# A change to a kernel

A Trainium2 kernel in raw Bass. Each change is traced through the code before it is run; then its result is given, and at the end why.

## The inputs

From the reference program:

~~~python
D_MODEL = 1024
BATCH = 1
SEQ = 1024
DEPTH = 2
DEC_BATCH = 8
DEC_SEQ = 4
PAST_LEN = 8192
PAGE_SIZE = 128
N_EVEN = (DEPTH + 1) // 2
N_ODD = DEPTH // 2
MLA_HEADS = 8
MLA_NOPE = 64
MLA_ROPE = 32
MLA_V = 64
MLA_Q_LORA = 384
MLA_KV_LORA = 256
MLA_WIDTH = MLA_HEADS * MLA_V
MLA_SCALE = (MLA_NOPE + MLA_ROPE) ** -0.5
ROPE_THETA = 10000.0
S5_GROUPS = 32
S5_GROUP_CH = 16
S5_STATE = 64
S5_WIDTH = S5_GROUPS * S5_GROUP_CH
NSA_HEADS = 16
NSA_KV_GROUPS = 2
NSA_REP = NSA_HEADS // NSA_KV_GROUPS
NSA_HEAD_DIM = 64
NSA_WIDTH = NSA_HEADS * NSA_HEAD_DIM
NSA_KV_WIDTH = NSA_KV_GROUPS * NSA_HEAD_DIM
NSA_BLOCK = 64
NSA_TOPK = 16
NSA_WINDOW = 512
NSA_QCHUNK = 64
NSA_SCALE = NSA_HEAD_DIM ** -0.5
FORCED_BONUS = float(NSA_REP + 1)
Q_BLOCK = 128
EPS = 1e-6
EVEN_SIZES = (MLA_Q_LORA, MLA_KV_LORA, MLA_ROPE, MLA_WIDTH, S5_WIDTH, S5_WIDTH)
EVEN_IN = sum(EVEN_SIZES)
ODD_SIZES = (NSA_WIDTH,) + (NSA_KV_WIDTH,) * 6 + (3 * NSA_HEADS, NSA_WIDTH)
ODD_IN = sum(ODD_SIZES)
~~~

The reference program's inputs, by name, type and shape:

~~~text
x_prompt: float32 [1, 1024, 1024]
x_sample: float32 [8, 4, 1024]
cache_mla: float32 [1, 640, 128, 288]
state_s5: float32 [1, 8, 32, 64, 2]
cache_nsa_kv: float32 [1, 640, 128, 4, 2, 64]
state_nsa_win: float32 [1, 8, 512, 2, 2, 64]
page_table: int32 [8, 64]
norm_even: float32 [1, 1024]
w_in_even: float32 [1, 1024, 2208]
mla_g_q: float32 [1, 384]
mla_g_kv: float32 [1, 256]
mla_w_uq: float32 [1, 384, 8, 96]
mla_w_uk: float32 [1, 256, 8, 64]
mla_w_uv: float32 [1, 256, 8, 64]
s5_lambda_re: float32 [1, 32, 64]
s5_lambda_im: float32 [1, 32, 64]
s5_log_dt: float32 [1, 32]
s5_b_re: float32 [1, 32, 64, 16]
s5_b_im: float32 [1, 32, 64, 16]
s5_c_re: float32 [1, 32, 16, 64]
s5_c_im: float32 [1, 32, 16, 64]
s5_d: float32 [1, 32, 16]
s5_w_glu: float32 [1, 512, 512]
s5_b_glu: float32 [1, 512]
w_out_even: float32 [1, 1024, 1024]
norm_odd: float32 [1, 1024]
w_in_odd: float32 [1, 1024, 2864]
nsa_pe_k: float32 [1, 64, 64]
nsa_pe_v: float32 [1, 64, 64]
nsa_phi1_k: float32 [1, 4096, 64]
nsa_phi2_k: float32 [1, 64, 64]
nsa_phi1_v: float32 [1, 4096, 64]
nsa_phi2_v: float32 [1, 64, 64]
w_out_odd: float32 [1, 1024, 1024]
norm_final: float32 [1024]
~~~

## The kernel

This version passes the check below. Parts that the changes do not touch are left out, as marked.

~~~python
from contextlib import ExitStack
import numpy as np
import concourse.bass as bass
import concourse.mybir as mybir
F32 = mybir.dt.float32
I32 = mybir.dt.int32
ALU = mybir.AluOpType
ACT = mybir.ActivationFunctionType
AX = mybir.AxisListType.X
ds = bass.ds
P = 128
D_MODEL, SEQ, DB, DT = 1024, 1024, 8, 4
NS = DB * DT
NTOK = SEQ + NS
NTILE = SEQ // P
KD = D_MODEL // P
PAST, PAGE = 8192, 128
NPAGE = PAST // PAGE
# ... lines 19 to 21 left out
MH, NOPE, ROPE, MV = 8, 64, 32, 64
QL, KVL = 384, 256
ROW = KVL + ROPE
QD = NOPE + ROPE
# ... lines 26 to 37 left out
KVW = NG * HD
# ... lines 39 to 45 left out
        self.engine, self.sem, self.n = engine, sem, 0
# ... lines 47 to 62 left out
        block = ctx.enter_context(nc.Block())
        @block.sync
        def _(sp):
            sp.dma_start(c["ident"][:], a["c_ident"]).then_inc(s_load, 16)
            sp.dma_start(c["causal"][:], a["c_causal"]).then_inc(s_load, 16)
            sp.dma_start(c["winlow"][:], a["c_winlow"]).then_inc(s_load, 16)
            sp.dma_start(c["pages"][:], a["page_table"].rearrange("b p -> (b p)").unsqueeze(0)).then_inc(s_load, 16)
            sp.wait_ge(s_load, 64)
class TilePrep:
    def __init__(self, nc, c, S, x, h, hT, st, g):
        self.nc, self.c, self.S, self.x, self.h, self.hT, self.st, self.g = nc, c, S, x, h, hT, st, g
# ... lines 74 to 76 left out
        nc, S, st = self.nc, self.S, self.st
# ... lines 78 to 82 left out
        nc, S, st = self.nc, self.S, self.st
# ... lines 84 to 90 left out
        nc, S = self.nc, self.S
        pe.wait_ge(S["rs"], 2)
        for k in range(KD):
            t = nc.tensor.transpose(self.c["bank"][:, k // 4, (k % 4) * n:(k % 4 + 1) * n], self.h[:n, k * P:(k + 1) * P], self.c["ident"][:n, :n])
        t.then_inc(S["T"], 1)
    def turned(self, dve, n):
        nc, S = self.nc, self.S
        dve.wait_ge(S["T"], 1)
        for b in range(2):
            nc.vector.tensor_tensor(self.hT[:, 4 * b:4 * b + 4, :n], self.c["bank"][:, b, :4 * n].rearrange("p (k t) -> p k t", k=4),
                                    self.g[:, 4 * b:4 * b + 4].unsqueeze(2).broadcast_to((P, 4, n)), ALU.mult).then_inc(S["hT"], 1)
    def alone(self, n, src):
        nc, S = self.nc, self.S
        with nc.Block() as block:
            @block.sync
            def _(sp):
                self.load(sp, n, src)
            @block.scalar
            def _(act):
                self.squares(act, n)
            @block.tensor
            def _(pe):
                self.turn(pe, n)
            @block.vector
            def _(dve):
                self.norm(dve, n)
                self.turned(dve, n)
        next_iteration(nc, S.values())
def even_projection(nc, a, d, c, act_t):
    zaT, zbT, cqT, ckvT, krT = (act_t[k] for k in ("zaT", "zbT", "cqT", "ckvT", "krT"))
    bank = c["bank"]
# ... lines 122 to 124 left out
    tiles = [(i, P, i * P) for i in range(NTILE)] + [(NTILE, NS, SEQ)]
    groups = [tiles[3 * x:3 * x + 3] for x in range(3)]
    widths = [sum(n for _, n, _ in tl) for tl in groups]
    with ExitStack() as ctx:
        ctx.callback(nc.all_engine_barrier)
        def sb(name, shape):
            return ctx.enter_context(nc.sbuf_tensor(name, shape, F32))
# ... lines 132 to 150 left out
        S = {n: cleared(nc, ctx, "ev_s_" + n) for n in ["ss", "ms", "sd", "h", "tok", "lowc", "ss2", "ms2", "sd2", "cqn", "rows", "us", "dv"]}
# ... lines 152 to 155 left out
        order = []
# ... lines 157 to 172 left out
        with nc.Block() as block:
# ... lines 174 to 241 left out
            def _(pe):
                ident = c["ident"]
# ... lines 244 to 271 left out
                    nc.tensor.transpose(bank[:QD, f, 3 * n:4 * n], rows[:n, i % NL, ROW - QD:ROW], ident[:n, :n]).then_inc(ST["tr"], 1)
# ... lines 273 to 361 left out
                    V.tensor_copy(krT[NOPE:QD, tok0:tok0 + n], bank[NOPE:QD, f, 3 * n:4 * n]).then_inc(ST["evD"], 1)
                    f = turns.full(dve, ST, ("kv", i))
                    V.tensor_copy(ckvT[:, :, tok0:tok0 + n], bank[:, f, :2 * n].rearrange("p (k t) -> p k t", k=2)).then_inc(ST["evD"], 1)
# ... lines 365 to 371 left out
                    V.tensor_copy(uS[:, e, :, :np_ // CH], bank[:, f, :np_].rearrange("p (k j) -> p j k", j=CH)).then_inc(SF["evD"], 1)
# ... lines 373 to 397 left out
def attention(nc, c, block, S, buf, units, qT, kdim):
    bank = c["bank"]
# ... lines 400 to 428 left out
                t = nc.tensor.transpose(pT_ps[:, b * P:(b + 1) * P], p[:, u % 2, b * P:(b + 1) * P], c["ident"][:])
# ... lines 430 to 451 left out
    def _(act):
        for u in range(n):
            act.wait_ge(S["mx"], u + 1)
            if u >= 2:
                act.wait_ge(S["tr"], u - 1)
                act.wait_ge(S["rd"], u - 1)
            nc.scalar.activation(p[:, u % 2, :width(u)], scores_ps(u)[:, :width(u)], ACT.Exp, bias=nmax[:, u % 2:u % 2 + 1],
                                 accum_out=den[:, u % 2:u % 2 + 1]).then_inc(S["exp"], 1)
            if ("act", u) in side:
                side["act", u](act)
    @block.vector
    def _(dve):
        link = Chain(dve, S["dv"])
        def maximum(u):
# ... lines 466 to 468 left out
            nc.vector.tensor_reduce(nmax[:, u % 2:u % 2 + 1], scores_ps(u)[:, :width(u)], AX, ALU.max, negate=True).then_inc(S["mx"], 1)
        def turned(u):
            dve.wait_ge(S["exp"], u + 1)
# ... lines 472 to 475 left out
            if u >= 2:
                dve.wait_ge(S["pv"], u - 1)
            nc.vector.tensor_copy(pT[:, u % 2, :width(u)], pT_ps[:, :width(u)]).then_inc(S["pT"], 1)
        def out(u):
            dve.wait_ge(S["pv"], u + 1)
# ... lines 481 to 495 left out
def mla_prompt(nc, a, d, c, act_t):
    cqT, ckvT, krT, oa, qlat, qrope = (act_t[k] for k in ("cqT", "ckvT", "krT", "oa", "qlat", "qrope"))
    bank = c["bank"]
    with ExitStack() as ctx:
        ctx.callback(nc.all_engine_barrier)
        def sb(name, shape):
            return ctx.enter_context(nc.sbuf_tensor(name, shape, F32))
# ... lines 503 to 513 left out
        S = {n: cleared(nc, ctx, "mp_s_" + n) for n in ["tab", "w", "pre", "ev"] + ATT_SEMS}
        half = ROPE // 2
        with nc.Block() as block:
            @block.sync
            def _(sp):
                sp.dma_start(cosT[NOPE:QD], a["c_rope_cosT"]).then_inc(S["tab"], 16)
                sp.dma_start(sinT[NOPE:QD], a["c_rope_sinT"]).then_inc(S["tab"], 16)
                sp.wait_ge(S["tab"], 32)
        with nc.Fori(0, MH) as h:
            with nc.Block() as block:
                @block.sync
                def _(sp):
                    uq = a["mla_w_uq"][0].rearrange("(k p) h e -> p k h e", p=P)
                    sp.dma_start(wq[:, :, 0:QD], uq[:, :, ds(h, 1), :].rearrange("p k h e -> p k (h e)")).then_inc(S["w"], 16)
                    for lo, src in ((QD, NOPE + half), (QD + half, NOPE)):
                        sp.dma_start(wq[:, :, lo:lo + half], uq[:, :, ds(h, 1), src:src + half].rearrange("p k h e -> p k (h e)")).then_inc(S["w"], 16)
                    for dst, src in ((wk, a["mla_w_uk"]), (wv, a["mla_w_uv"])):
                        sp.dma_start(dst[:], src[0].rearrange("(k p) h e -> p k h e", p=P)[:, :, ds(h, 1), :].rearrange("p k h e -> p k (h e)")).then_inc(S["w"], 16)
# ... lines 532 to 544 left out
                        t = nc.tensor.transpose(bank[:NOPE, 7, k * P:(k + 1) * P], wk[:, k, :], c["ident"][:])
# ... lines 546 to 555 left out
                def dve_before(dve, link):
                    for j, (t0, n) in enumerate(parts):
# ... lines 558 to 563 left out
                        nc.vector.tensor_tensor(qT[NOPE:QD, t0:t0 + n], rt[NOPE:QD, 0, :n], rt[NOPE:QD, 1, :n], ALU.add).then_inc(S["ev"], 1)
# ... lines 565 to 567 left out
                    nc.vector.tensor_copy(wkT[:].rearrange("p k e -> p (k e)"), bank[:NOPE, 7, 0:2 * P]).then_inc(S["ev"], 1)
                    for j in range(2):
                        dve.wait_ge(S["pre"], 5 + j)
                        nc.vector.tensor_copy(krT[:NOPE, j * 512:(j + 1) * 512], bank[:NOPE, 2 * j, :]).then_inc(S["qk"], 1)
                    dve.wait_ge(S["pre"], 7)
                    link(nc.vector.tensor_copy(qlat[:, :, ds(h, 1), :].rearrange("p k h t -> p k (h t)"), bank[:, 4, 0:2 * NS].rearrange("p (k t) -> p k t", k=2)))
                    nc.vector.tensor_copy(qrope[NOPE:QD, ds(h, 1), :].rearrange("p h t -> p (h t)"), qT[NOPE:QD, SEQ:NTOK]).then_inc(S["qk"], 1)
# ... lines 575 to 583 left out
class Ring:
    def __init__(self, order, size=4, base=0):
        self.size, self.base = size, base
        self.names = [name for name, _ in order]
        self.place = {name: n for n, name in enumerate(self.names)}
        counts = {"D": 0, "A": 0}
        self.emptied = []
        for _, by in order:
            counts[by] += 1
            self.emptied.append((by, counts[by]))
        self.at = 0
    def fill(self, pe, S, name):
        n = self.place[name]
        assert n == self.at
        self.at += 1
        if n >= self.size:
            by, count = self.emptied[n - self.size]
            pe.wait_ge(S["ev" + by], count)
        return self.base + n % self.size
    def full(self, eng, S, name):
        n = self.place[name]
        eng.wait_ge(S["tr"], n + 1)
        return self.base + n % self.size
    def wait_emptied(self, eng, S, name):
        by, count = self.emptied[self.place[name]]
        eng.wait_ge(S["ev" + by], count)
def mla_sample(nc, a, d, c, act_t):
    ckvT, krT, oa, qlat, qrope = (act_t[k] for k in ("ckvT", "krT", "oa", "qlat", "qrope"))
    bank = c["bank"]
    NQ = MH * DT
    GP = 4
    NSG = NPAGE // (4 * GP)
    NN = DB * NSG
    AHEAD = 2
    with ExitStack() as ctx:
        ctx.callback(nc.all_engine_barrier)
        def sb(name, shape):
# ... lines 621 to 632 stand in the diff
        pnT = sb("ms_pnT", [DT, NQ])
        nm = sb("ms_nm", [P, 2, NSG])
        nmn = sb("ms_nmn", [NQ, 1])
        gd = sb("ms_gd", [P, 2, NSG])
        gdn = sb("ms_gdn", [NQ, 1])
        cm = sb("ms_cm", [P, 1])
        row = sb("ms_row", [1, NQ])
        row4 = sb("ms_row4", [1, 4, NQ])
        nM = sb("ms_nM", [P, 1])
        one = sb("ms_one", [1, 1])
        w = sb("ms_w2", [P, NSG])
        wd = sb("ms_wd", [P, NSG])
        oc = sb("ms_oc", [P, KVL + 1])
        rd = sb("ms_rd", [NQ, 1])
        ol = sb("ms_ol", [NQ, KVL])
        olT = sb("ms_olT", [P, 2, MH, DB, DT])
        sel = sb("ms_sel", [P, NQ])
# ... lines 650 to 656 stand in the diff
        def has(b):
            return 0 <= b < DB
        def inside(m):
            return 0 <= m < NN
        steps = range(-2, NN + 4)
# ... lines 662 to 668 stand in the diff
                pair_fills(2 * m + 2)
            if h == 0 and has(b - 1):
                order.append((("nM", b - 1), "D"))
            if inside(m - 1):
                order.append((("pT", m - 1), "A"))
            if h == 1 and has(b):
                order.append((("pn", b), "D"))
            if inside(m + 1):
                pair_fills(2 * m + 3)
            if h == 3 and has(b + 1):
                order.append((("new", b + 1), "D"))
            if h == 3 and has(b):
                order.append((("row", b), "D"))
# ... lines 682 to 686 left out
        ring = Ring(order)
# ... lines 688 to 690 left out
        def fetch(eng, m, g, pages):
            for j, page in enumerate(pages):
                eng.dma_start(pg[:, 4 * GP * (m % NSG) + GP * g + j, :], a["cache_mla"][0, ds(page, 1)].rearrange("a p r -> (a p) r")).then_inc(s_group[4 * (m % NSG) + g], 16)
# ... lines 694 to 696 left out
        with nc.Block() as block:
            @block.sync
            def _(sp):
                def new_rows(b):
                    if b >= 2:
                        sp.wait_ge(S["pv"], NSG * (b - 2) + 1)
                    sp.dma_start(new[:, b % 2, :], a["o_mla_rows_sample"][0, b]).then_inc(S[f"new{b % 2}"], 16)
                for m in range(NN):
                    b, h = divmod(m, NSG)
                    pages = numbers(SP, b * NPAGE + 3 * GP * h, 3 * GP)
                    if m >= NSG:
                        sp.wait_ge(S["pv"], m - NSG + 1)
# ... lines 709 to 719 left out
            def _(pe):
                def turn(r):
                    m, half = divmod(r, 2)
                    for g in range(2):
                        slot = 4 * (m % NSG) + 2 * half + g
                        pe.wait_ge(s_group[slot], 16 * GP * (m // NSG + 1))
                        for k in range(2):
                            f = ring.fill(pe, S, (f"k{k}", r, g))
# ... lines 728 to 753 stand in the diff
                    f = ring.fill(pe, S, ("new", b))
                    o = bank[:NQ, f, 0:DT]
                    for k in range(2):
                        nc.tensor.matmul(o, q[:, b % 2, k, :], ckvT[:, k, SEQ + b * DT:SEQ + (b + 1) * DT], start=k == 0, stop=False)
                    nc.tensor.matmul(o, qr[:QD, b % 2, :], knew[:QD, b % 2, :], start=False, stop=True).then_inc(S["tr"], 1)
                def new_turn(b):
                    pe.wait_ge(S["en"], b + 1)
                    f = ring.fill(pe, S, ("pn", b))
                    nc.tensor.transpose(bank[:DT, f, 0:NQ], sn[:], c["ident"][:NQ, :NQ]).then_inc(S["tr"], 1)
                def probs(m):
                    pe.wait_ge(S["exp"], m + 1)
                    f = ring.fill(pe, S, ("pT", m))
                    for j in range(GP):
                        t = nc.tensor.transpose(bank[:, f, j * P:(j + 1) * P], p[:, m % 2, j * P:(j + 1) * P], c["ident"][:])
                    t.then_inc(S["tr"], 1)
                def values(m):
                    b, h = divmod(m, NSG)
                    ring.wait_emptied(pe, S, ("pT", m))
                    if h == 0:
                        if b >= 1:
                            pe.wait_ge(S["oc"], b)
# ... lines 775 to 781 left out
                    t.then_inc(S["pv"], 1)
                def tail_row(b):
                    pe.wait_ge(S["cm"], b + 1)
                    f = ring.fill(pe, S, ("row", b))
                    nc.tensor.transpose(bank[:1, f, 0:P], cm[:], c["ident"][:]).then_inc(S["tr"], 1)
                def tail_spread(b):
                    pe.wait_ge(S["wx"], b + 1)
                    f = ring.fill(pe, S, ("nM", b))
                    nc.tensor.matmul(bank[:, f, 0:1], row4[:].rearrange("p j r -> p (j r)"), one[:], start=True, stop=True).then_inc(S["tr"], 1)
                def tail_sum(b):
                    pe.wait_ge(S["oc"], b + 1)
                    f = ring.fill(pe, S, ("osum", b))
                    nc.tensor.matmul(bank[:NQ, f, 0:KVL + 1], sel[:], oc[:], start=True, stop=True).then_inc(S["tr"], 1)
# ... lines 795 to 798 left out
                        t = nc.tensor.transpose(bank[:, f, k * NQ:(k + 1) * NQ], ol[:, k * P:(k + 1) * P], c["ident"][:NQ, :NQ])
# ... lines 800 to 824 left out
                        tail_turn(b - 1)
                pe.wait_ge(s_v, 32)
                ring.wait_emptied(pe, S, ("olT", DB - 1))
                f = ring.fill(pe, S, "oa")
                for h in range(MH):
                    for k in range(2):
# ... lines 831 to 836 stand in the diff
                def late(m):
                    nonlocal pages
                    b, h = divmod(m, NSG)
                    if h == 0:
                        pages = numbers(AC, b * NPAGE + 3 * GP * NSG, GP * NSG)
                    if m >= NSG:
                        act.wait_ge(S["pv"], m - NSG + 1)
                    fetch(act, m, 3, pages[GP * h:GP * (h + 1)])
                def latents(r):
                    for g in range(2):
                        f = ring.full(act, S, ("k1", r, g))
# ... lines 848 to 856 stand in the diff
                    if m >= 2:
                        act.wait_ge(S["tr"], ring.place["pT", m - 2] + 1)
                    nc.scalar.activation(p[:, m % 2, :], bank[:, 4 + m % 2, :], ACT.Exp, bias=nm[:, b % 2, h:h + 1], accum_out=gd[:, b % 2, h:h + 1]).then_inc(S["exp"], 1)
                    if h == 0:
                        nc.scalar.activation(sn[:], sn[:], ACT.Exp, bias=nm[:NQ, b % 2, 0:1], accum_out=gdn[:]).then_inc(S["en"], 1)
                def probs(m):
                    f = ring.full(act, S, ("pT", m))
                    if m >= 2:
                        act.wait_ge(S["pv"], m - 1)
                    nc.scalar.activation(pT[:, m % 2, :], bank[:, f, :], ACT.Copy).then_inc(S["evA"], 1)
                def weights(b):
                    ring.wait_emptied(act, S, ("nM", b))
                    nc.scalar.activation(w[:], nm[:, b % 2, :], ACT.Exp, bias=nM[:], scale=-1.0).then_inc(S["ww"], 1)
                for m in range(AHEAD):
                    late(m)
                for m in steps:
                    b, h = divmod(m, NSG)
# ... lines 874 to 886 left out
            def _(dve):
                link = Chain(dve, S["dv"])
                V = nc.vector
                def latents(r):
                    for g in range(2):
                        f = ring.full(dve, S, ("k0", r, g))
# ... lines 893 to 905 stand in the diff
                    V.tensor_tensor(sn[:], bank[:NQ, f, 0:DT], mask[:], ALU.add).then_inc(S["evD"], 1)
                    ring.wait_emptied(dve, S, ("new", b))
                    link(V.tensor_reduce(nmn[:], sn[:], AX, ALU.max, negate=True))
                def new_turned(b):
                    f = ring.full(dve, S, ("pn", b))
                    V.tensor_copy(pnT[:], bank[:DT, f, 0:NQ]).then_inc(S["evD"], 1)
                def maximum(m):
                    b, h = divmod(m, NSG)
                    dve.wait_ge(S["sc"], m + 1)
                    t = V.tensor_reduce(nm[:, b % 2, h:h + 1], bank[:, 4 + m % 2, :], AX, ALU.max, negate=True)
                    if h == 0:
                        link(t)
                        t = V.tensor_tensor(nm[:NQ, b % 2, 0:1], nm[:NQ, b % 2, 0:1], nmn[:], ALU.min)
                    t.then_inc(S["mx"], 1)
                    if h == NSG - 1:
                        dve.wait_ge(S["mx"], m + 1)
                        V.tensor_reduce(cm[:], nm[:, b % 2, :], AX, ALU.min).then_inc(S["cm"], 1)
                def tail_row(b):
                    f = ring.full(dve, S, ("row", b))
                    V.tensor_reduce(row[:], bank[:1, f, 0:P].rearrange("p (j r) -> p r j", j=4), AX, ALU.min).then_inc(S["evD"], 1)
                    ring.wait_emptied(dve, S, ("row", b))
                    V.tensor_copy(row4[:], row[:].unsqueeze(1).broadcast_to((1, 4, NQ))).then_inc(S["wx"], 1)
                def tail_spread(b):
                    f = ring.full(dve, S, ("nM", b))
                    V.tensor_copy(nM[:], bank[:, f, 0:1]).then_inc(S["evD"], 1)
                def tail_weigh(b):
                    dve.wait_ge(S["ww"], b + 1)
                    dve.wait_ge(S["en"], b + 1)
                    dve.wait_ge(S["exp"], NSG * (b + 1))
                    dve.wait_ge(S["pv"], NSG * (b + 1))
                    g4 = gd[:, b % 2, :]
                    link(V.tensor_tensor(gd[:NQ, b % 2, 0:1], gd[:NQ, b % 2, 0:1], gdn[:], ALU.add))
                    link(V.tensor_tensor(wd[:], w[:], g4, ALU.mult))
                    link(V.tensor_reduce(oc[:, KVL:KVL + 1], wd[:], AX, ALU.add))
                    link(V.tensor_scalar(oc[:, 0:KVL], o_ps(0), w[:, 0:1], None, ALU.mult))
                    for h in range(1, NSG):
                        t = V.scalar_tensor_tensor(out=oc[:, 0:KVL], in0=o_ps(h), scalar=w[:, h:h + 1], in1=oc[:, 0:KVL], op0=ALU.mult, op1=ALU.add)
                        if h < NSG - 1:
                            link(t)
                    t.then_inc(S["oc"], 1)
                def tail_scale(b):
                    f = ring.full(dve, S, ("osum", b))
                    link(V.reciprocal(rd[:], bank[:NQ, f, KVL:KVL + 1]))
                    V.tensor_scalar(ol[:], bank[:NQ, f, 0:KVL], rd[:], None, ALU.mult).then_inc(S["evD"], 1)
                def tail_turned(b):
                    f = ring.full(dve, S, ("olT", b))
                    for k in range(2):
                        t = V.tensor_copy(olT[:, k, :, b, :], bank[:, f, k * NQ:(k + 1) * NQ].rearrange("p (h t) -> p h t", h=MH))
                    t.then_inc(S["evD"], 1)
                V.memset(qr[:NOPE], 0.0).then_inc(S["zero"], 1)
                V.memset(knew[:NOPE], 0.0).then_inc(S["zero"], 1)
                V.memset(one[:], 1.0).then_inc(S["zero"], 1)
                dve.wait_ge(S["zero"], 3)
                dve.wait_ge(s_w, 32)
                for m in steps:
                    b, h = divmod(m, NSG)
                    if h == 2 and has(b + 1):
                        queries(b + 1)
                    if inside(m + 1):
                        latents(2 * m + 2)
                    if h == 0 and has(b - 1):
# ... lines 967 to 984 left out
                V.tensor_copy(oa[:NS, NTILE, :], bank[:NS, f, :]).then_inc(S["evD"], 1)
                ring.wait_emptied(dve, S, "oa")
def s5_matrices(nc, a, d, c, m):
    bank = c["bank"]
    with ExitStack() as ctx:
        ctx.callback(nc.all_engine_barrier)
        def sb(name, shape):
            return ctx.enter_context(nc.sbuf_tensor(name, shape, F32))
# ... lines 993 to 1027 left out
        with nc.Block() as block:
# ... lines 1029 to 1047 left out
            def _(pool):
                nc.gpsimd.memset(toep[:], 0.0).then_inc(s_zero, 1)
            @block.scalar
            def _(act):
                act.wait_ge(s_lam, 16 * 6)
                nc.scalar.activation(w[:, 0], ldt[:], ACT.Exp).then_inc(s_act, 1)
                act.wait_ge(s_arg, 1)
                nc.scalar.activation(w[:, 2], w[:, 1], ACT.Exp).then_inc(s_act, 1)
                act.wait_ge(s_arg, 2)
                nc.scalar.activation(m["rot"][:, 1], w[:, 4], ACT.Sin).then_inc(s_act, 1)
                nc.scalar.activation(w[:, 5], w[:, 4], ACT.Sin, scale=0.5).then_inc(s_act, 1)
                load_c(act, 1, "s5_c_im")
# ... lines 1060 to 1064 left out
                        t = nc.tensor.transpose(bank[:, 0, (2 * i + hf) * P:(2 * i + hf + 1) * P], c_in[:, i, hf, :], c["ident"][:])
# ... lines 1066 to 1069 left out
                        t = nc.tensor.transpose(bank[:, 4 * i + k // 4, (k % 4) * P:(k % 4 + 1) * P], xb[:, i, k].rearrange("p j q -> p (j q)"), c["ident"][:])
# ... lines 1071 to 1161 left out
def s5_prompt(nc, a, d, c, m, hlast):
    bank = c["bank"]
    HK = NPAIR // 2
    HG = SG // 2
    out, binT, toep = m["out"], m["binT"], m["toep"]
    with ExitStack() as ctx:
        ctx.callback(nc.all_engine_barrier)
        def sb(name, shape):
            return ctx.enter_context(nc.sbuf_tensor(name, shape, F32))
# ... lines 1171 to 1180 left out
        S = {n: cleared(nc, ctx, "sp_s_" + n) for n in names}
        for hf in range(2):
            k0 = HK * hf
            with nc.Block() as block:
                @block.sync
                def _(sp):
                    for j in range(CH):
                        sp.dma_start(u[SC * j:SC * (j + 1)], d["u"].rearrange("(g q) j k -> q g j k", q=SC)[:, HG * hf:HG * (hf + 1), j, :]).then_inc(S["u"], 16)
                    for q4 in range(4):
                        sp.wait_ge(S["g"], q4 + 1)
                        for i in range(CH):
                            sp.dma_start(d["y"].rearrange("(k r p) i c -> p r k i c", p=SC, r=2)[:, q4 // 2, k0 + 4 * (q4 % 2):k0 + 4 * (q4 % 2) + 4, i, :],
                                         y[SC * i:SC * (i + 1), 4 * q4:4 * q4 + 4, :]).then_inc(S["st"], 16)
                    sp.wait_ge(S["st"], 16 * CH * 4)
# ... lines 1195 to 1217 left out
                def _(act):
                    for q4 in range(4):
                        act.wait_ge(S["y"], q4 + 1)
                        nc.scalar.activation(y[:, 4 * q4:4 * q4 + 4, :].rearrange("p g k -> p (g k)"), bank[:, 4 + q4, :], ACT.Gelu_apprx_tanh).then_inc(S["g"], 1)
# ... lines 1222 to 1267 left out
    bank = c["bank"]
# ... lines 1269 to 1272 left out
        def sb(name, shape):
            return ctx.enter_context(nc.sbuf_tensor(name, shape, F32))
# ... lines 1275 to 1283 left out
        S = {n: cleared(nc, ctx, "ss_s_" + n) for n in names}
        with nc.Block() as block:
            @block.sync
            def _(sp):
                for t4 in range(DT):
                    sp.dma_start(u[LO + SC * t4:LO + SC * (t4 + 1)], d["us"].rearrange("(g q) t b -> q g t b", q=SC)[:, :, t4, :]).then_inc(S["ld"], 16)
                sp.dma_start(st_in[:], a["state_s5"][0].rearrange("b (k r) n c -> (b k) (r n) c", r=2)).then_inc(S["ld"], 16)
                sp.wait_ge(S["g"], 2)
                for t4 in range(DT):
                    sp.dma_start(d["ys"].rearrange("(g p) t b -> p g t b", p=SC)[:, :, t4, :], y[LO + SC * t4:LO + SC * (t4 + 1)]).then_inc(S["st"], 16)
                sp.wait_ge(S["so"], 2)
                sp.dma_start(a["o_s5_state_sample"][0].rearrange("b (k r) n c -> (b k) (r n) c", r=2), st_s[:]).then_inc(S["st"], 16)
                sp.dma_start(a["o_s5_state_prompt"][0, 0].rearrange("(k r) n c -> k (r n) c", r=2), st_p[:]).then_inc(S["st"], 16)
                sp.wait_ge(S["st"], 16 * (DT + 2))
# ... lines 1298 to 1301 left out
                    x = nc.tensor.transpose(bank[:, 0, i * P:(i + 1) * P], st_in[:, :, i], c["ident"][:])
# ... lines 1303 to 1316 left out
                    nc.tensor.transpose(bank[:, 4, i * P:(i + 1) * P], hl[:, i].rearrange("p b k -> p (b k)"), c["ident"][:])
                    x = nc.tensor.transpose(bank[:NPAIR, 5, i * P:(i + 1) * P], hlast[:, i, :], c["ident"][:])
                x.then_inc(S["stt"], 1)
            @block.scalar
            def _(act):
                act.wait_ge(S["y"], 1)
                for r in range(2):
                    nc.scalar.activation(y[LO:P].rearrange("p (k r) b -> p r k b", r=2)[:, r], bank[LO:P, 6 + r, 0:NPAIR * DB].rearrange("p (k b) -> p k b", b=DB),
                                         ACT.Gelu_apprx_tanh).then_inc(S["g"], 1)
# ... lines 1326 to 1347 left out
    bank = c["bank"]
    with ExitStack() as ctx:
        ctx.callback(nc.all_engine_barrier)
        def sb(name, shape):
            return ctx.enter_context(nc.sbuf_tensor(name, shape, F32))
# ... lines 1353 to 1364 left out
        S = {n: cleared(nc, ctx, "eo_s_" + n) for n in names}
        with nc.Block() as block:
            @block.sync
            def _(sp):
                sp.dma_start(wg[:], a["s5_w_glu"][0].rearrange("(k p) n -> p k n", p=P)).then_inc(s_wg, 16)
                sp.dma_start(bg[:], a["s5_b_glu"][0].rearrange("(k p) -> p k", p=P), allow_slow_non_contiguous=True).then_inc(s_wg, 16)
                for k in range(KD):
                    sp.dma_start(wo[:, k], a["w_out_even"][0, k * P:(k + 1) * P, :]).then_inc(s_wo, 16)
# ... lines 1373 to 1375 left out
                def _(sp):
                    sp.wait_ge(s_wg, 32)
                    if j < 2:
                        for i in range(CH):
                            src = d["y"].rearrange("(e p) i k -> p e i k", p=P)[:, :, i, j * 64:(j + 1) * 64]
                            sp.dma_start(gT[:, :, i * 64:(i + 1) * 64], src).then_inc(S["g"], 16)
                    else:
                        sp.dma_start(gT[:, :, 0:NS], d["ys"].rearrange("(e p) t b -> p e (t b)", p=P)).then_inc(S["g"], 16)
                @block.tensor
                def _(pe):
                    pe.wait_ge(S["g"], 16 * (CH if j < 2 else 1))
                    pe.wait_ge(s_wg, 32)
                    for e in range(4):
                        for k in range(4):
                            t = nc.tensor.matmul(bank[:, e, :n], wg[:, k, e * P:(e + 1) * P], gT[:, k, :n], start=k == 0, stop=k == 3)
                        t.then_inc(S["mm"], 1)
                @block.scalar
                def _(act):
                    for e in range(4):
                        act.wait_ge(S["mm"], e + 1)
                        if e >= 2:
                            act.wait_ge(S["dv"], 2 * (e - 1))
                        nc.scalar.activation(sg[:, e % 2, :n], bank[:, e, :n], ACT.Sigmoid, bias=bg[:, e:e + 1]).then_inc(S["sg"], 1)
# ... lines 1399 to 1411 left out
        def iteration(after=None, now=None, before=None):
            with nc.Block() as block:
                @block.sync
                def _(sp):
                    if now:
                        sp.dma_start(x[:now[0]], now[3]).then_inc(S["x"], 16)
                    if before:
                        sp.dma_start(d["x1"][ds(before[1], before[0]), :], x1[:before[0]]).then_inc(S["st"], 16)
                        sp.wait_ge(S["st"], 16)
# ... lines 1421 to 1434 left out
                                t = nc.tensor.transpose(bank[:, 0, k * n:(k + 1) * n], sg[:n, 0, k * P:(k + 1) * P], c["ident"][:n, :n])
                            t.then_inc(S["T"], 1)
                @block.scalar
                def _(act):
                    if after:
                        n, tok0, i = after[:3]
                        nc.scalar.activation(sg[:n, 0, :], oa[:n, ds(i, 1), :].rearrange("p i e -> p (i e)"), ACT.Copy).then_inc(S["T"], 1)
                        if now:
                            act.wait_ge(S["o"], 2)
                        nc.scalar.activation(mixb[:, :, :n], zbT[:, :, ds(tok0, n)], ACT.Copy).then_inc(S["mix"], 1)
# ... lines 1445 to 1463 left out
        iteration(after=prompt(0))
        iteration(after=prompt(1), now=prompt(0))
        with nc.Fori(1, NTILE - 1) as i:
            iteration(after=(P, (i + 1) * P, i + 1), now=prompt(i), before=(P, (i - 1) * P, i - 1))
        iteration(after=sample, now=prompt(NTILE - 1), before=prompt(NTILE - 2))
        iteration(now=sample, before=prompt(NTILE - 1))
        iteration(before=sample)
def odd_projection(nc, a, d, c, o):
    kv, ksT, kwT, gate, kTs = (o[k] for k in ("kv", "ksT", "kwT", "gate", "kTs"))
    bank = c["bank"]
# ... lines 1474 to 1476 left out
    tiles = [(i, P, i * P) for i in range(NTILE)] + [(NTILE, NS, SEQ)]
    groups = [tiles[3 * x:3 * x + 3] for x in range(3)]
    widths = [sum(n for _, n, _ in tl) for tl in groups]
    with ExitStack() as ctx:
        ctx.callback(nc.all_engine_barrier)
        def sb(name, shape):
            return ctx.enter_context(nc.sbuf_tensor(name, shape, F32))
# ... lines 1484 to 1497 left out
        S = {n: cleared(nc, ctx, "op_s_" + n) for n in ["ss", "ms", "sd", "h", "dv"]}
# ... lines 1499 to 1501 left out
        order = []
# ... lines 1503 to 1518 left out
        with nc.Block() as block:
# ... lines 1520 to 1602 left out
            def _(pe):
                ident = c["ident"]
# ... lines 1605 to 1681 left out
                    V.tensor_copy(kv_rows(i, 0, 512), bank[:n, f, :]).then_inc(SK["evD"], 1)
# ... lines 1683 to 1687 left out
                        V.tensor_copy(kwT[:HD, :, tok0:tok0 + n], bank[:HD, f, 2 * n:4 * n].rearrange("p (g t) -> p g t", g=2)).then_inc(ST["evD"], 1)
                    else:
                        V.tensor_copy(kTs[:].rearrange("p j t -> p (j t)"), bank[:, f, 0:2 * n]).then_inc(ST["evD"], 1)
# ... lines 1691 to 1695 left out
                    V.tensor_scalar(qS[:, e % NQS, :widths[x3]], bank[:, f, :widths[x3]], NSA_SCALE, None, ALU.mult).then_inc(SF["evD"], 1)
# ... lines 1697 to 1715 left out
def compress(nc, a, d, c, o):
    kv, kcT, vc, kcp, vcp = (o[k] for k in ("kv", "kcT", "vc", "kcp", "vcp"))
    bank = c["bank"]
    HP = NPAGE // 2
    QP = HP // 2
    NC = 2 * NTILE
    NN = 2 * DB
    NBUF = 3
    with ExitStack() as ctx:
        ctx.callback(nc.all_engine_barrier)
        def sb(name, shape):
            return ctx.enter_context(nc.sbuf_tensor(name, shape, F32))
# ... lines 1728 to 1730 left out
        bias = sb("cm_bias", [P, 1])
        pg = sb("cm_pg", [P, NBUF, HP, 2 * KVW])
# ... lines 1733 to 1736 left out
        S = {n: cleared(nc, ctx, "cm_s_" + n) for n in names}
# ... lines 1738 to 1761 left out
            def _(sp):
                load_weights(sp, 0)
                for n in range(NN):
                    load_half(sp, SP, 0, n)
# ... lines 1766 to 1838 left out
def nsa_prompt(nc, a, d, c, o):
    kv, ksT, kwT, gate, kcp, vcp, oall = (o[k] for k in ("kv", "ksT", "kwT", "gate", "kcp", "vcp", "oall"))
    bank = c["bank"]
    NC = 2 * NTILE
    KQ = HD + 1
    NPS, NST, NPT = 4, 8, 3
    QUAD = 4
    W32 = 32
    with ExitStack() as ctx:
        ctx.callback(nc.all_engine_barrier)
        def sb(name, shape):
            return ctx.enter_context(nc.sbuf_tensor(name, shape, F32))
        qT = sb("np_q", [P, NH, SEQ])
        cmask = sb("np_cmask", [P, NTILE, NC])
        sc = sb("np_sc", [P, QUAD, NTILE, W32])
        cm = sb("np_cm", [P, 3, QUAD, NTILE])
# ... lines 1855 to 1865 left out
        S = {n: cleared(nc, ctx, "np_s_" + n) for n in ["sc", "mx", "exp", "tr", "evA", "evD", "pv", "rd", "o", "cx", "ce", "cp", "dv"]}
# ... lines 1867 to 1877 left out
        per = 2 * NTILE
        at, holder, place, issued = 0, [None] * 4, [], [[] for _ in range(n)]
# ... lines 1880 to 1910 left out
        order = []
# ... lines 1912 to 1926 left out
        ring = Ring(order, 2, 4)
        with nc.Block() as block:
# ... lines 1929 to 1941 left out
            def _(pe):
# ... lines 1943 to 1960 left out
                        t = nc.tensor.transpose(bank[:, f, (b - lo) * P:(b - lo + 1) * P], p[:, u % NPS, b * P:(b + 1) * P], c["ident"][:])
                    t.then_inc(S["tr"], 1)
                def weighted(u, ci):
# ... lines 1964 to 1968 left out
                    slot = (first[u] + ci) % NPT
# ... lines 1970 to 1992 left out
                                t = nc.tensor.transpose(bank[:, f, m * P:(m + 1) * P], sc[:, x, 4 * j:4 * j + 4, :].rearrange("p i n -> p (i n)"), c["ident"][:])
# ... lines 1994 to 2020 left out
            def _(act):
                act.dma_start(qT[HD:KQ], a["c_slope"].unsqueeze(0)).then_inc(s_tab, 16)
                def exponent(u):
# ... lines 2024 to 2028 left out
                    nc.scalar.activation(p[:, u % NPS, :width(u)], scores_ps(u)[:, :width(u)], ACT.Exp, bias=nmax[:, u % NST:u % NST + 1],
                                         accum_out=den[:, u % NST:u % NST + 1]).then_inc(S["exp"], 1)
# ... lines 2031 to 2080 left out
                    V.tensor_reduce(nmax[:, u % NST:u % NST + 1], ps[:, :width(u)], AX, ALU.max, negate=True).then_inc(S["mx"], 1)
# ... lines 2082 to 2129 left out
def nsa_sample(nc, a, d, c, o):
# ... lines 2131 to 2134 left out
    GP = 4
    NU = NPAGE // (2 * GP)
    NN = DB * NU
# ... lines 2138 to 2141 left out
    with ExitStack() as ctx:
        ctx.callback(nc.all_engine_barrier)
        def sb(name, shape):
            return ctx.enter_context(nc.sbuf_tensor(name, shape, F32))
        qall = sb("ns_qall", [P, NR, NS])
        q = sb("ns_q", [P, 2, 2, NQ])
        pg = sb("ns_pg", [P, NPAGE, 2 * KVW])
        kT = sb("ns_kT", [P, 2, 2, 512])
# ... lines 2150 to 2152 left out
        sn = sb("ns_sn", [NQ, 2, 2, DT])
# ... lines 2154 to 2174 left out
        nm = sb("ns_nm", [P, 2, NU])
        nmn = sb("ns_nmn", [NQ, 2])
        gd = sb("ns_gd", [P, 2, NU])
        gdn = sb("ns_gdn", [NQ, 2])
        cm = sb("ns_cm", [P, 1])
# ... lines 2180 to 2185 left out
        oc = sb("ns_oc", [P, HD + 1])
# ... lines 2187 to 2241 left out
        with nc.Block() as block:
# ... lines 2243 to 2262 left out
            def _(pool):
                nc.gpsimd.memset(q[:, 1], 0.0).then_inc(s_zero, 1)
                pool.wait_ge(s_w, 16 * 17)
                for n in range(NN):
                    b, u = divmod(n, NU)
                    pool.wait_ge(S["sel"], b + 1)
                    if b >= 1:
                        pool.wait_ge(S["s"], n - NU + 1)
                    nc.gpsimd.tensor_tensor(comb[:, u, :].rearrange("p (m k) -> p m k", k=BLK), kalibi[:].unsqueeze(1).broadcast_to((P, 8, BLK)),
                                            selp[:, b % 2, u, :].unsqueeze(2).broadcast_to((P, 8, BLK)), ALU.add).then_inc(S["cb"], 1)
# ... lines 2273 to 2361 left out
            def _(pe):
                ident = c["ident"]
# ... lines 2364 to 2642 left out
        def sb(name, shape):
            return ctx.enter_context(nc.sbuf_tensor(name, shape, F32))
# ... lines 2645 to 2660 left out
            def _(sp):
                for k in range(KD):
                    sp.dma_start(wo[:, k], a["w_out_odd"][0, k * P:(k + 1) * P, :]).then_inc(s_w, 16)
                sp.dma_start(gf[:], a["norm_final"].partition_broadcast(P)).then_inc(s_w, 16)
                for b in range(DB):
                    for k in range(3):
                        sp.dma_start(os[DT * b:DT * (b + 1), k], d["os"][b, :, k, :].rearrange("(h t) x -> t h x", t=DT)).then_inc(s_os, 16)
                sp.wait_ge(s_w, 16 * (KD + 1))
                sp.wait_ge(s_os, 16 * 3 * DB)
# ... lines 2670 to 2714 left out
                def _(sp):
                    if now:
                        main_load(sp, now[0], now[1])
                    if after:
                        prep_load(sp, after[0], after[1])
                    if before:
                        final_store(sp, before[0], before[1](sp))
                @block.tensor
                def _(pe):
                    if now:
                        main_products(pe, now[0])
                    if after:
                        prep_turn(pe, after[0])
                @block.scalar
                def _(act):
                    if before:
                        final_squares(act, before[0])
                @block.vector
                def _(dve):
                    link = Chain(dve, S["dv"])
                    if after:
                        prep_gate(dve, after[0], after[2](dve, link))
                    if before:
                        final_norm(dve, link, before[0])
                        dve.wait_ge(S["y"], 1)
                    if now:
                        main_add(dve, now[0])
                    if after:
                        if now:
                            dve.wait_ge(S["mm"], 2)
                        prep_turned(dve, after[0])
# ... lines 2746 to 2765 left out
def build(nc, a):
# ... lines 2767 to 2776 left out
    with ExitStack() as ctx:
        def sb(name, shape, dt=F32):
            return ctx.enter_context(nc.sbuf_tensor(name, shape, dt))
# ... lines 2780 to 2783 left out
        with ExitStack() as even:
# ... lines 2785 to 2788 left out
            with nc.sbuf_tensor("cqT", [P, 3, NTOK], F32, side="right") as act_t["cqT"]:
# ... lines 2790 to 2883 left out
~~~

## The check

Each version is built for the chip and then run in the instruction-level simulator with its race detector on. The run must end, and the outputs must be finite and agree with the reference within bounds. A version can fail by a data race, a semaphore race, a deadlock, NaN or inf, wrong values, a read of memory that it has not written, or a refusal by the build. The simulator fills memory that was never written with NaN and refuses most reads of bytes that still belong to an earlier tile.

## Change 1, to the kernel above

~~~diff
--- before.py
+++ after.py
@@ -621,12 +621,14 @@
             return ctx.enter_context(nc.sbuf_tensor(name, shape, F32))
         pg = sb("ms_pg", [P, NPAGE, ROW])
         kT = sb("ms_kT", [P, 3, 2, 2, 512])
-        rT = sb("ms_rT", [P, 3, 2, 512])
+        pk = sb("ms_pk", [P, 2, 4, GP * ROPE])
+        rT = sb("ms_rT", [P, 2, 512])
         p = sb("ms_p", [P, 2, 512])
         pT = sb("ms_pT", [P, 2, 512])
         mask = sb("ms_mask", [NQ, DT])
         q = sb("ms_q", [P, 2, 2, NQ])
         qr = sb("ms_qr", [P, 2, NQ])
+        qr4 = sb("ms_qr4", [P, 2, NQ])
         knew = sb("ms_knew", [P, 2, DT])
         new = sb("ms_new", [DT, 2, ROW])
         sn = sb("ms_sn", [NQ, DT])
@@ -650,7 +652,7 @@
         wv = sb("ms_wv", [P, 2, MW])
         s_w = cleared(nc, ctx, "ms_s_w")
         s_v = cleared(nc, ctx, "ms_s_v")
-        names = ["new0", "new1", "q", "tr", "evD", "evA", "sc", "mx", "exp", "en", "pv", "dv", "cm", "wx", "ww", "oc", "zero", "fin"]
+        names = ["new0", "new1", "q", "tr", "evD", "evA", "sc", "mx", "exp", "en", "pv", "dv", "cm", "wx", "ww", "oc", "zero", "fin", "pk"]
         S = {n: cleared(nc, ctx, "ms_s_" + n) for n in names}
         s_group = [cleared(nc, ctx, f"ms_s_group{i}") for i in range(4 * NSG)]
         SP, AC = mybir.EngineType.SP, mybir.EngineType.Activation
@@ -662,7 +664,9 @@
         order = []
         def pair_fills(r):
             for g in range(2):
-                order.extend([(("k0", r, g), "D"), (("k1", r, g), "A"), (("r", r, g), "AD"[g])])
+                order.extend([(("k0", r, g), "D"), (("k1", r, g), "A")])
+            if r % 2:
+                order.append((("r", r // 2), "D"))
         for m in steps:
             b, h = divmod(m, NSG)
             if inside(m + 1):
@@ -728,26 +732,30 @@
                             for j in range(GP):
                                 t = nc.tensor.transpose(bank[:, f, j * P:(j + 1) * P], pg[:, GP * slot + j, k * P:(k + 1) * P], c["ident"][:])
                             t.then_inc(S["tr"], 1)
-                        f = ring.fill(pe, S, ("r", r, g))
-                        for j in range(GP):
-                            t = nc.tensor.transpose(bank[:QD, f, j * P:(j + 1) * P], pg[:, GP * slot + j, ROW - QD:ROW], c["ident"][:])
+                    if half:
+                        pe.wait_ge(S["pk"], 4 * (m + 1))
+                        f = ring.fill(pe, S, ("r", m))
+                        for g in range(4):
+                            t = nc.tensor.transpose(bank[:, f, g * P:(g + 1) * P], pk[:, m % 2, g, :], c["ident"][:])
                         t.then_inc(S["tr"], 1)
                 def score(m):
                     b = m // NSG
                     for r in (2 * m, 2 * m + 1):
                         for g in range(2):
-                            for part in ("k0", "k1", "r"):
+                            for part in ("k0", "k1"):
                                 ring.wait_emptied(pe, S, (part, r, g))
+                    ring.wait_emptied(pe, S, ("r", m))
                     if m >= 2:
                         pe.wait_ge(S["exp"], m - 1)
-                    for k in range(3):
+                    for k in range(2):
                         for x in range(4):
                             r, g = 2 * m + x // 2, x % 2
-                            o = bank[x * NQ:(x + 1) * NQ, 4 + m % 2, :]
-                            if k < 2:
-                                t = nc.tensor.matmul(o, q[:, b % 2, k, :], kT[:, r % 3, g, k, :], start=k == 0, stop=False)
-                            else:
-                                t = nc.tensor.matmul(o, qr[:QD, b % 2, :], rT[:QD, r % 3, g, :], start=False, stop=True)
+                            nc.tensor.matmul(bank[x * NQ:(x + 1) * NQ, 4 + m % 2, :], q[:, b % 2, k, :], kT[:, r % 3, g, k, :], start=k == 0, stop=False)
+                    for s_ in range(4):
+                        for j in range(GP):
+                            x = (j + s_) % 4
+                            o = bank[x * NQ:(x + 1) * NQ, 4 + m % 2, j * P:(j + 1) * P]
+                            t = nc.tensor.matmul(o, qr4[ROPE * j:ROPE * (j + 1), b % 2, :], rT[ROPE * j:ROPE * (j + 1), m % 2, x * P:(x + 1) * P], start=False, stop=s_ == 3)
                     t.then_inc(S["sc"], 1)
                 def new_scores(b):
                     pe.wait_ge(S["q"], b + 1)
@@ -831,6 +839,15 @@
                         t = nc.tensor.matmul(bank[:NS, f, h * MV:(h + 1) * MV], olT[:, k, h].rearrange("p b t -> p (b t)"), wv[:, k, h * MV:(h + 1) * MV],
                                              start=k == 0, stop=k == 1)
                 t.then_inc(S["tr"], 1)
+            @block.gpsimd
+            def _(pool):
+                for m in range(NN):
+                    for g in range(4):
+                        slot = 4 * (m % NSG) + g
+                        pool.wait_ge(s_group[slot], 16 * GP * (m // NSG + 1))
+                        if m >= 2:
+                            pool.wait_ge(S["tr"], ring.place["r", m - 2] + 1)
+                        nc.gpsimd.tensor_copy(pk[:, m % 2, g, :].rearrange("p (j r) -> p j r", r=ROPE), pg[:, GP * slot:GP * (slot + 1), KVL:ROW]).then_inc(S["pk"], 1)
             @block.scalar
             def _(act):
                 pages = None
@@ -848,9 +865,6 @@
                         if r >= 3:
                             act.wait_ge(S["sc"], (r - 3) // 2 + 1)
                         nc.scalar.activation(kT[:, r % 3, g, 1, :], bank[:, f, :], ACT.Copy).then_inc(S["evA"], 1)
-                        if g == 0:
-                            f = ring.full(act, S, ("r", r, g))
-                            nc.scalar.activation(rT[:QD, r % 3, 0, :], bank[:QD, f, :], ACT.Copy).then_inc(S["evA"], 1)
                 def exponent(m):
                     b, h = divmod(m, NSG)
                     act.wait_ge(S["mx"], m + 1)
@@ -893,13 +907,18 @@
                         if r >= 3:
                             dve.wait_ge(S["sc"], (r - 3) // 2 + 1)
                         V.tensor_copy(kT[:, r % 3, g, 0, :], bank[:, f, :]).then_inc(S["evD"], 1)
-                        if g:
-                            f = ring.full(dve, S, ("r", r, g))
-                            V.tensor_copy(rT[:QD, r % 3, 1, :], bank[:QD, f, :]).then_inc(S["evD"], 1)
+                    if r % 2:
+                        m = r // 2
+                        f = ring.full(dve, S, ("r", m))
+                        if m >= 2:
+                            dve.wait_ge(S["sc"], m - 1)
+                        V.tensor_copy(rT[:, m % 2, :], bank[:, f, :]).then_inc(S["evD"], 1)
                 def queries(b):
                     for k in range(2):
                         V.tensor_copy(q[:, b % 2, k, :].rearrange("p (h t) -> p h t", t=DT), qlat[:, k, :, b * DT:(b + 1) * DT])
                     V.tensor_copy(knew[NOPE:QD, b % 2, :], krT[NOPE:QD, SEQ + b * DT:SEQ + (b + 1) * DT])
+                    for j in range(4):
+                        V.tensor_copy(qr4[ROPE * j:ROPE * (j + 1), b % 2, :].rearrange("p (h t) -> p h t", t=DT), qrope[NOPE:QD, :, b * DT:(b + 1) * DT])
                     V.tensor_copy(qr[NOPE:QD, b % 2, :].rearrange("p (h t) -> p h t", t=DT), qrope[NOPE:QD, :, b * DT:(b + 1) * DT]).then_inc(S["q"], 1)
                 def new_maximum(b):
                     f = ring.full(dve, S, ("new", b))
~~~

### Trace

1. The hunks in order.
 - Buffers: `rT` shrinks from `[P,3,2,512]` to `[P,2,512]`. `pk [P,2,4,128]` and `qr4 [P,2,32]` are new.
 - Semaphore `"pk"` is added.
 - `pair_fills`: the per-(r,g) `"r"` fill becomes one fill `("r", r // 2)` per odd r, drained by "D".
 - PE `turn`: on odd r it waits on `pk` and makes four full transposes of `pk`.
 - PE `score`: waits change, two K=128 passes stay, and sixteen K=32 matmuls replace the K=96 pass on bank 4 + m%2.
 - A `@block.gpsimd` body copies the rope columns of `pg` into `pk`.
 - ACT `latents` loses its `rT` copy.
 - DVE `latents` gets one full `rT` copy per odd r, and `queries` gets four `qr4` copies.

2. Space. `rT` goes from 12288 to 4096 bytes per partition, `pk` takes 2·4·128·4 = 4096 and `qr4` takes 256. The net is −3840 bytes, so no overflow comes from here. One semaphore is added; the total cannot be formed from the printed lines.

3. Do the ring's names, order and counts agree? `order` for r=0 is k0 g0(D), k1 g0(A), k0 g1(D), k1 g1(A). For r=1 the same four come, then `("r",0)`(D). PE runs k0,k1 for g=0,1, then `if half: ... ring.fill(pe, S, ("r", m))`, with m=0 for r=1. `assert n == self.at` holds. DVE drains k0 g0, k0 g1, then `("r", m)`, which is the "D" order. ACT drains k1 g0, k1 g1. The removed ACT increments on `evA` match the removed "A" entries. For the last r=63, the name is `("r",31)` on all three. Each fill still increments `tr` once: `t.then_inc(S["tr"], 1)` follows the four-group loop.

4. `pk` data. GpSimd reads `pg[:, GP * slot:GP * (slot + 1), KVL:ROW]`, shape [128,4,32], and writes 128 columns viewed as (j r), also [128,4,32]. Both are SBUF, so no PSUM operand reaches GpSimd. `slot = 4 * (m % NSG) + g` is the fetch index, since `fetch` fills page 16·(m%4)+4g+j. The waited value, 64·(m//4+1), equals the one PE uses.

5. Is `pk` reused safely? At m=2, GpSimd waits `ring.place["r", 0] + 1` on `tr`, reached when PE's transposes of slot 0 complete. At m=31 it waits for `("r",29)`. PE waits `4 * (m + 1)`: 4 at m=0, 128 at m=31. Could a later copy supply the count while an earlier one is unfinished? The Trainium skill says a GpSimd instruction completes only when all eight cores are done, and each core takes its share of N before N+1. Four completions per m are therefore the right four. GpSimd never reads what GpSimd wrote, so the inter-core warning does not arise.

6. Is `pg` overwritten before GpSimd has read it? Step m of a fetch waits `pv >= m - NSG + 1`. That `pv` follows `probs`, `exp`, `score`, the emptying of `("r", m-4)`, PE's transposes and the `pk` wait. So the GpSimd reads come before it, and so do its waits on `s_group`; the next increments of that semaphore cannot race with them.

7. Does the chain deadlock? DVE's `rT` copy waits `sc >= m - 1` for m>=2. The copy for m+1 belongs to the fill made in step m, after `("pT", m - 1)`. That fill needs `exp(m-1)`, hence `score(m-1)`, already issued on PE. The copy needs `sc >= m`, which `score(m-1)` gives. GpSimd at m needs only its fetches and `("r", m-2)`, an earlier fill. The PE and ACT step loops are partly left out, but `order` fixes these fills. First trip: step −1 makes r=0,1; m=0 has no reuse wait. No cycle appears.

8. Layout of `rT`. Transposing `pk[:, m%2, g, :]` puts row 32j+r, columns g·128+token, so `rT[32j:32j+32, x*P:(x+1)*P]` is page j of group x. All 128 partitions and 512 columns of the bank are written before DVE copies them. The K passes put page j of group x=2·half+g at columns j·128 of quadrant x; the new output is `j * P:(j + 1) * P` of quadrant x. The products match. For x=2, j=1 (s_=1), page 1 of group 2 lands at partitions 64–95, columns 128–255.

9. `qr4` provenance. Four copies read `qrope[NOPE:QD, :, ...]` (32 rows from 64) to rows 0, 32, 64 and 96. All rows are written before `q` is raised by the following `qr` copy on the same DVE queue. The skill calls that queue strict FIFO, with a pipeline flush between ops. Each copy has a single SBUF input, so none of them can be the first instruction of the two-input quadrant hang. Its first reader, `score(0)`, sits behind the same `q` signal as `q` itself; the exact PE call order is left out. Reuse: `queries(b+1)` runs in step 4b+2, after DVE's copy for r=2(4b+1)+3, made in step 4b+1, waited `sc >= 4b+1`. The last reader of that half, `score(4b-1)`, is done.

10. `rT` halves: m writes half m%2 after `sc >= m-1`, meaning scores 0..m−2 are complete. `score(m)` waits `("r", m)` through `evD`.

11. Accumulation bits. Each quadrant x gets `start` at k=0 over 512 columns, then k=1, then four slices with `start=False`. For fixed x the pairs (s_,j) cover j=0..3 once each, and the one at s_=3 carries stop. Nothing clears bits midway. Operands at base 32j with output at 32x are tile positions the skill lists, 96 included.

12. Can two row tiles write one bank × quadrant at once? The order is (0,0),(1,1),(2,2),(3,3),(0,1),(1,2),(2,3),(3,0), and so on. Neighbours hit different quadrants, but (1,1) and (0,1) both write quadrant 1, three instructions apart, from different row tiles. The skill's PSUM page says writes from different row tiles into one bank × quadrant at the same time raise a collision; its TensorE page says concurrent tiles may start about 4 ns apart, whereas 128 columns take about 53 ns in bf16. The rotation spaces these writes, yet no semaphore separates them. The skill also says MATMULs start and complete in program order, which orders accumulation and makes the `sc` increment on the last matmul sound. It also measures column tiles of one row, such as (0,0) and (0,1), running concurrently. Only if the row group stays busy until (0,0) ends is (1,1), issued 4 ns after (0,0), nearly finished when (0,1) starts. This stays open as a chip hazard; nothing printed shows the check treating in-order writes of one queue as a race.

13. Numerics: the old pass had 64 zero query rows; the new pass sums the same 32 products. No NaN source appears, since `rT`, `qr4` and `pk` are fully written. `qr` and its zero rows still serve `new_scores`.

14. Weighing. Ring order, semaphore values, layouts and reuse close. The riskiest new access is the set of sixteen row-tiled matmuls into bank 4 + m%2. `x = (j + s_) % 4` keeps neighbours on separate quadrants, and PE program order covers the sums. A pass is forecast, with a PSUM conflict between row tiles as the leading alternative.

Verdict before the run: it passes the check (chance of passing: 70 in 100).

### Result

The version failed with a data race.

~~~text
PsumBankConflict: PSUM bank conflict (core 0): PE WRITE(bank) and the earlier PE WRITE(bank) both use PSUM bank 4, partitions 32-63, and nothing orders them: the earlier instruction is PE instruction #1919 and engine PE is only synchronized with PE instructions through #1893. PSUM collision: two Tensor Engine matmuls from different row tiles (stationary operands at SBUF partitions 32 and 0, tiling mode 32x32) write the same PSUM bank quadrant (partitions 32-63 and 32-63) without ordering. The PE array runs different row tiles of one tiling mode concurrently; on trn2 this is NRT error 1004 (PSUM_COLLISION) at 4 or more fp32 columns per matmul and silently wrong sums at 1-2 columns.
Prior Instruction I-7530 :  PE Matmult out=[dt.float32@bank_set+133248:[[4096, 32], [1, 128]]] in=[dt.float32@ms_rT_set+32896:[[1024, 32], [1, 128]], dt.float32@ms_qr4_set+2048:[[64, 32], [1, 32]]] start_tensor_calc=False stop_tensor_calc=False tile_size=(32, 32) tile_position=(32, 32) 
Current Instruction I-7533 :  PE Matmult out=[dt.float32@bank_set+133120:[[4096, 32], [1, 128]]] in=[dt.float32@ms_rT_set+128:[[1024, 32], [1, 128]], dt.float32@ms_qr4_set:[[64, 32], [1, 32]]] start_tensor_calc=False stop_tensor_calc=False tile_size=(32, 32) tile_position=(0, 32) 
~~~

## Trying a fix

Step 12 found it: (1,1) then (0,1) are I-7530 at tile (32, 32) and I-7533 at (0, 32), both on bank 4, partitions 32-63; the earlier is PE #1919, synchronization reaches #1893. A completion wait between `s_` rounds can supply order, since row tiles share quadrants only across rounds.

~~~diff
--- before.py
+++ after.py
@@ -653,5 +653,5 @@
         s_w = cleared(nc, ctx, "ms_s_w")
         s_v = cleared(nc, ctx, "ms_s_v")
-        names = ["new0", "new1", "q", "tr", "evD", "evA", "sc", "mx", "exp", "en", "pv", "dv", "cm", "wx", "ww", "oc", "zero", "fin", "pk"]
+        names = ["new0", "new1", "q", "tr", "evD", "evA", "sc", "mx", "exp", "en", "pv", "dv", "cm", "wx", "ww", "oc", "zero", "fin", "pk", "rt"]
         S = {n: cleared(nc, ctx, "ms_s_" + n) for n in names}
         s_group = [cleared(nc, ctx, f"ms_s_group{i}") for i in range(4 * NSG)]
@@ -753,8 +753,12 @@
                             nc.tensor.matmul(bank[x * NQ:(x + 1) * NQ, 4 + m % 2, :], q[:, b % 2, k, :], kT[:, r % 3, g, k, :], start=k == 0, stop=False)
                     for s_ in range(4):
+                        if s_:
+                            pe.wait_ge(S["rt"], 3 * m + s_)
                         for j in range(GP):
                             x = (j + s_) % 4
                             o = bank[x * NQ:(x + 1) * NQ, 4 + m % 2, j * P:(j + 1) * P]
                             t = nc.tensor.matmul(o, qr4[ROPE * j:ROPE * (j + 1), b % 2, :], rT[ROPE * j:ROPE * (j + 1), m % 2, x * P:(x + 1) * P], start=False, stop=s_ == 3)
+                        if s_ < 3:
+                            t.then_inc(S["rt"], 1)
                     t.then_inc(S["sc"], 1)
                 def new_scores(b):
~~~

Within a round the four row tiles write four different quadrants; each later round waits until `rt` reaches 3 * m + s_, which the previous round's last matmul raises, and matmuls complete in order. Three increments per m match the three waits, so no deadlock arises. The risks are one more semaphore against an unseen total, a checker that wants more than the last matmul's increment, and a second fault hidden so far in the new GpSimd path. Chance of passing: 85 in 100.

The patched version failed with a data race.

~~~text
RaceCondition: Single-core race (core 0)
READ(ms_gdn) without proper synchronization with prior op WRITE(ms_gdn) which is Activation instruction #193, but this READ is only synchronized with Activation instructions through #191.
Prior Instruction I-12055 : ACT Activation out=[dt.float32@ms_sn_set:[[4, 32], [1, 4]], dt.float32@ms_gdn_set:[[1, 32], [1, 1]]] in=[dt.float32@ms_sn_set:[[4, 32], [1, 4]], dt.float32@ms_nm_set+4:[[8, 32], [1, 1]], 1, 0] func=ActivationFunctionType.Exp  update:S[ms_s_en]++1
Current Instruction I-14118 : DVE TensorTensor wait:S[ms_s_pv]>=4 out=[dt.float32@ms_gd_set:[[8, 32], [1, 1]]] in=[dt.float32@ms_gd_set:[[8, 32], [1, 1]], dt.float32@ms_gdn_set:[[1, 32], [1, 1]]] op=AluOpType.add  update:S[ms_s_dv]++1
~~~

### A second try, on top of the first

The row-tile fault is gone; a fault it hid now shows. The prior write's offset 4 in `nm` means odd b; the read's `gd` offset 0 and `S[ms_s_pv]>=4` mean `tail_weigh(0)`. So `exponent(4)` overwrote the single `gdn` before it was read, and no printed line orders them. Before, `r` of (12, 1) stood four fills after `k1` of (12, 0), so its DVE drain followed that ACT copy, which comes after `exponent(4)`. `pair_fills` without the per-group `r` fill leaves `k0` of (12, 1) as the last such DVE drain, and it stands four after `k1` of (11, 1), drained by ACT before `exponent(4)`. A repair can hold the `gdn` write until the previous read; `oc`, raised at the end of `tail_weigh`, supplies that. Of the other single buffers, `w`, `nM`, `cm`, `row4`, `oc` and `pnT` have printed waits.

~~~diff
--- before.py
+++ after.py
@@ -877,4 +877,6 @@
                     nc.scalar.activation(p[:, m % 2, :], bank[:, 4 + m % 2, :], ACT.Exp, bias=nm[:, b % 2, h:h + 1], accum_out=gd[:, b % 2, h:h + 1]).then_inc(S["exp"], 1)
                     if h == 0:
+                        if b >= 1:
+                            act.wait_ge(S["oc"], b)
                         nc.scalar.activation(sn[:], sn[:], ACT.Exp, bias=nm[:NQ, b % 2, 0:1], accum_out=gdn[:]).then_inc(S["en"], 1)
                 def probs(m):
~~~

With `oc` at b, `tail_weigh(b - 1)` has read `gdn`, so the next write is ordered. The same wait also orders reuse of the `gd` halves. The risk is deadlock: `tail_weigh(b - 1)` needs `weights(b - 1)` and the last `probs` of that batch, which must precede this activation on ACT. The step loop, which likely gives that order, is left out. A further order lost with the removed ring fills could still appear. Chance of passing: 84 in 100.

The patched version passed the check.

The run confirms that both races are gone in the patched version, which was not run on a chip. It tests both patches together. The patch cures both faults, giving up overlap between `s_` rounds; two halves of `gdn` should also do. The second try's "have printed waits" rests on left-out lines too: whether those waits cover each buffer's last read depends on step loops that are not printed, and for `pnT` the read itself is not printed.

## Why change 1 failed

The deciding rule stands on the PSUM page of the Trainium skill: different row tiles may not write one bank quadrant at the same time, and software must order them. Disjoint columns do not help. Before the change the rope pass ran as K=96 matmuls from row 0, so all of them shared one row tile. The page reports error 1004 on chips at 4 or more columns; no run of this exact spacing there is shown.

The second fault has another rule: a single buffer filled by one engine and read by another needs the next fill ordered after the last read. For `gdn` that order was never written as a wait of its own. Before the change the ring's evacuation waits ordered `exponent(4)`'s write before `tail_weigh(0)`'s read, by way of the DVE's order in lines left out, and the shorter fill list moved those waits to other drains.

The trace in hindsight. Step 12 reached the exact pair, "(1,1) and (0,1) both write quadrant 1, three instructions apart", then let it go with "nothing printed shows the check treating in-order writes of one queue as a race". The stated check fails a version for a data race, and the PSUM page leaves the ordering of row tiles to software. In-order start and completion does not stop two streams from overlapping.

Step 14 repeats the mistake: "keeps neighbours on separate quadrants" covers only adjacent matmuls, and PE order covers the order of sums, not simultaneous writes.

Step 3 checked that names, order and counts of the ring agree, and they do. It did not ask which orders between ACT and DVE the removed fills had carried, and no step looked at `gdn`, which the diff never touches. So the summary in step 14, "Ring order, semaphore values, layouts and reuse close", was false for reuse.

Step 9 leans on "a pipeline flush between ops" without the Vector page's warning that the flush is no data-visibility fence. Neither failure depends on it.

To carry over. When one pass is split into row tiles, list for each PSUM bank quadrant which row tiles write it: two different ones of one tiling mode with no synchronisation between them conflict, even on disjoint columns and several instructions apart on the PE queue. When fills leave a shared ring, also list the buffers whose reuse was ordered only through the ring's waits, and check that an order remains for each or supply one.
